# A change to a kernel

A Trainium2 kernel in raw Bass. Each change is traced through the code before it is run; then its result is given, and at the end why.

## The inputs

From the reference program:

~~~python
D_MODEL = 2048
BATCH = 1
SEQ = 256
DEPTH = 2
GRID_W = 64
CTX_LEN = 256
ROPE_THETA = 10000.0
Q_BLOCK = 128
LN_EPS = 1e-6
RMS_EPS = 1e-6
A_HEADS = 8
A_Q_LORA = 768
A_KV_LORA = 512
A_NOPE = 128
A_ROPE = 64
A_V = 128
A_SCALE = (A_NOPE + A_ROPE) ** -0.5
B_HEADS = 8
B_KV_HEADS = 2
B_GROUP = B_HEADS // B_KV_HEADS
B_HEAD_DIM = 128
B_SCALE = B_HEAD_DIM ** -0.5
A_WIDTH = A_HEADS * A_V
B_WIDTH = B_HEADS * B_HEAD_DIM
ATTN_WIDTH = A_WIDTH + B_WIDTH
ATTN_IN = A_Q_LORA + A_KV_LORA + A_ROPE + B_WIDTH + 2 * B_KV_HEADS * B_HEAD_DIM + ATTN_WIDTH
C_EXPAND = 2
C_WIDTH = C_EXPAND * D_MODEL
C_GROUPS = 16
C_GROUP_DIM = C_WIDTH // C_GROUPS
N_EVEN = (DEPTH + 1) // 2
N_ODD = DEPTH // 2
DEEPNORM_ALPHA = (2.0 * DEPTH) ** 0.25
DEEPNORM_BETA = (8.0 * DEPTH) ** -0.25
DEPTH_2 = 1
CHUNK = 64
D_MIX = D_MODEL
D_CONV = D_MIX // 2
D_SSM = D_MIX - D_CONV
CONV_WIDTH = 31
SSM_GROUP = 16
SSM_GROUPS = D_SSM // SSM_GROUP
SSM_STATE = 64
N_MEM = 256
MEM_HEADS = 4
EPS = 1e-6
def setup_inputs(seed=0):
    out = dict(first_inputs(seed))
    for name, value in second_inputs(seed + 1).items():
        if name != "x":
            out[name + "_2"] = value
    return out
def setup_inputs(seed=0):
    import zlib
    import numpy as np
    out = dict(_drawn_inputs(seed))
    spreads = {}
    factors = {'ctx': 7.685,
     'c_ctx': 4.068,
     'ada_b': 8.0,
     'ln_b': 3.04,
     'wq_b': 7.668,
     'q_lora_norm': 8.0,
     'kv_lora_norm': 8.0,
     'wkv_b': 3.464,
     'q_norm_b': 8.0,
     'k_norm_b': 8.0,
     'conv_ln_b_2': 4.048,
     'ssm_lam_re_2': 64.0,
     'norm_mem_g_2': 8.0,
     'mem_norm_g_2': 6.256,
     'norm_ffn_g_2': 8.0,
     'peer_w_q_2': 2.935,
     'peer_keys_2': 2.911,
     'peer_u_2': 3.246,
     'peer_v_2': 2.948}
    for name, (base, spread) in spreads.items():
        noise = np.random.default_rng([zlib.crc32(name.encode()), seed]).standard_normal(out[name].shape)
        drawn = base * np.exp(spread * noise) if base else spread * noise
        out[name] = __import__('jax').numpy.asarray(drawn.astype(out[name].dtype))
    for name, factor in factors.items():
        out[name] = (out[name] * factor).astype(out[name].dtype)
    return out
~~~

## The kernel

This version passes the check below. Parts that the changes do not touch are left out, as marked.

~~~python
from contextlib import ExitStack
import numpy as np
import concourse.bass as bass
from concourse import mybir
F32 = mybir.dt.float32
F32R = mybir.dt.float32r
U32 = mybir.dt.uint32
ACT = mybir.ActivationFunctionType
ALU = mybir.AluOpType
AX_X = mybir.AxisListType.X
P = 128
D = 2048
KD = D // P
SEQ = 256
NT = SEQ // P
EPS = 1e-6
ALPHA = (2.0 * 2) ** 0.25
Q_LORA, KV_LORA, ROPE_A, HEADS, HD = 768, 512, 64, 8, 128
KV_HEADS = 2
A_SCALE = (HD + ROPE_A) ** -0.5
B_SCALE = HD ** -0.5
C_WIDTH, C_GROUPS, C_DIM = 4096, 16, 256
D_CONV, TAPS = 1024, 31
NC = D_CONV // P
# ... lines 25 to 28 left out
PH_TILES = 2
MEM_HEADS, MEM_HD = 4, 512
# ... lines 31 to 34 left out
K1 = 1024
# ... lines 36 to 50 left out
class Signal:
    def __init__(self, c, name, by=1):
        self.c, self.sem, self.by, self.value = c, c.ctx.enter_context(c.nc.semaphore(name)), by, 0
    def after(self, *names):
        self.value += self.by
        for name in names:
            assert name not in self.c.moments, name
            self.c.moments[name] = (self.sem, self.value)
        return self.sem
class Program:
    def __init__(self, c, eng, name):
        self.c, self.eng, self.name, self.passed = c, eng, name, {}
        self.side, self.rate, self.owed = [], 1, 0.0
    def wait_ge(self, *moments):
        for m in moments:
            if m is None:
                continue
            if isinstance(m, Signal):
                sem, value = m.sem, m.value
            else:
                while m not in self.c.moments:
                    self.c.stuck[self.name] = m
                    yield None
                sem, value = self.c.moments[m]
            if self.passed.get(sem.name, 0) < value:
                self.eng.wait_ge(sem, value)
                self.passed[sem.name] = value
    def aside(self, n=None):
        if n is None:
            self.owed += self.rate
            n = int(self.owed)
            self.owed -= n
            if not n:
                return
        left = n or -1
        while self.side and left:
            for step in self.side[0]:
                if step:
                    left -= 1
                    break
                yield None
            else:
                self.side.pop(0)
class Banks:
    def __init__(self, banks):
        self.banks, self.holder, self.next = banks, [None] * len(banks), 0
# ... lines 97 to 99 left out
        self.tiles, self.rate = tiles, rate
        self.K = W.shape[0] // P
        self.blocks = [(n, min(width, n1 - n)) for n in starts or range(n0, n1, width)]
# ... lines 103 to 108 left out
class Core:
    def __init__(self, nc, ctx, I, out):
        self.nc, self.ctx, self.I, self.out = nc, ctx, I, out
        self.moments, self.stuck = {}, {}
# ... lines 113 to 120 left out
        self.arena = self.sb("arena", [P, ARENA])
# ... lines 122 to 130 left out
        self.lin = Banks([self.ps(f"lin{i}") for i in range(4)])
        self.aux = Banks([self.ps(f"aux{i}") for i in range(4)])
        self.bank = {}
        self.ring_in = [Signal(self, f"ring_in{i}", 16) for i in range(2 * RING)]
        self.pe_full = Signal(self, "pe_bank_full")
        self.pe_used = Signal(self, "pe_weights_used")
        self.v_out = Signal(self, "dve_evicted")
        self.v_low = Signal(self, "dve_low_part")
        self.v_step = Signal(self, "dve_step")
        self.v_mod = Signal(self, "dve_modulation")
        self.a_out = Signal(self, "act_evicted")
        self.a_high = Signal(self, "act_high_part")
        self.a_step = Signal(self, "act_step")
# ... lines 144 to 146 left out
        self.mean = self.sb("mean_over_channels", [P, P])
# ... lines 148 to 152 left out
        self.st = self.sb("st", [P, 64])
# ... lines 154 to 171 left out
    def sb(self, name, shape, dt=F32):
        return self.ctx.enter_context(self.nc.sbuf_tensor(name, shape, dt))
    def ps(self, name):
        return self.ctx.enter_context(self.nc.psum_tensor(name, [P, 512], F32))
    def at(self, first, *shape):
        n = 1
        for s in shape:
            n *= s
        assert first + n <= ARENA, (first, shape)
        ap = self.arena[:, first:first + n]
        if len(shape) == 2:
            return ap.rearrange("p (a b) -> p a b", a=shape[0])
        if len(shape) == 3:
            return ap.rearrange("p (a b c) -> p a b c", a=shape[0], b=shape[1])
        return ap
    def at_r(self, first, n):
        self.r_views += 1
        t = self.nc.alloc_sbuf_tensor_at(f"parts{self.r_views}", [P, n], F32R,
                                         offset=self.base + 4 * (RING * SLOT + first))
        return t[:, :]
# ... lines 192 to 197 left out
    def col(self, name, j=None):
        a, w = COLS[name]
        return self.colpack[:, a:a + w] if j is None else self.colpack[:, a + j:a + j + 1]
# ... lines 201 to 231 left out
        program.rate = L.rate
def sp_weights(c, L):
    if L.rate is not None:
        c.sp.rate = L.rate * L.kc / L.every
# ... lines 236 to 245 left out
def pe_bank(c, banks, key):
    i = banks.next
    banks.next = (i + 1) % len(banks.banks)
    if banks.holder[i] is not None:
        yield from c.pe.wait_ge(("free", banks.holder[i]))
    banks.holder[i] = key
    c.bank[key] = banks.banks[i]
    return banks.banks[i]
def pe_rows(c, L, lhs, tiles):
    pe = c.pe
    for n, w in L.blocks:
        banks = {}
        for t in tiles:
            banks[t] = yield from pe_bank(c, c.lin, (L.name, n, t))
        for ch in L.chunks:
# ... lines 261 to 263 left out
            for t in tiles:
# ... lines 265 to 269 left out
                if names:
                    mm.then_inc(c.pe_full.after(*names), 1)
            yield from pe.aside()
def pe_cols(c, L, rhs, ready=lambda ch: ()):
    pe = c.pe
    for n, w in L.blocks:
        banks = {}
        for j in range(0, w // P, 2):
            banks[j] = yield from pe_bank(c, c.lin, (L.name, n, j))
        for ch in L.chunks:
            load = (L.name, n, ch)
            yield from pe.wait_ge(("in", load), *ready(ch))
            wt = c.slot(load, L.kc, w)
            for j in range(w // P):
# ... lines 284 to 290 left out
                if names:
                    mm.then_inc(c.pe_full.after(*names), 1)
            yield from pe.aside()
def v_copy_out(c, key, dst, src):
    yield from c.v.wait_ge(("full", key))
    c.nc.vector.tensor_copy(dst, src()).then_inc(c.v_out.after(("free", key)), 1)
# ... lines 297 to 299 left out
def rows_free(L, tiles, n0=None):
    return [("free", (L.name, n, t)) for n, _ in L.blocks for t in tiles]
def cols_free(L):
    return [("free", (L.name, n, j)) for n, w in L.blocks for j in range(0, w // P, 2)]
def a_high_of_weights(c, L, i):
# ... lines 305 to 313 left out
    c.nc.scalar.copy(c.w_parts[:, q, 0, 0:w], c.slot(load, L.kc, w)[:, k % L.kc, :]).then_inc(
        c.a_high.after(("high", L.name, i)), 1)
def v_low_of_weights(c, L, i):
    n, w = L.blocks[i // L.K]
    k = i % L.K
# ... lines 319 to 321 left out
    yield from c.v.wait_ge(("high", L.name, i))
    names = [("low", L.name, i)] + ([("used", load)] if k % L.kc == L.kc - 1 else [])
    c.nc.vector.tensor_tensor(c.w_parts[:, q, 1, 0:w], c.slot(load, L.kc, w)[:, k % L.kc, :],
                              c.w_parts[:, q, 0, 0:w].bitcast(F32), ALU.subtract).then_inc(c.v_low.after(*names), 1)
def x_slice(x, q):
    return slice(q * 1024, min((q + 1) * 1024, x.shape[1]))
def a_high_of_x(c, name, q, x, hi):
    s = x_slice(x, q)
    c.nc.scalar.copy(hi[:, s], x[:, s]).then_inc(c.a_high.after(("high", name, q)), 1)
def v_low_of_x(c, name, q, x, hi, lo):
    s = x_slice(x, q)
# ... lines 333 to 347 stand in the diff
            if x_turn is not None and i < L.K and k % 4 == 0:
                for part in ((0, 1) if k == 0 else (k // 4 + 1,)):
                    if part < L.K // 4:
                        yield from x_turn(part)
# ... lines 352 to 361 stand in the diff
                    mm.then_inc(c.pe_full.after(*names), 1)
            if k in at:
                yield from at[k](i // L.K)
            if k % L.every == L.every - 1:
                yield from pe.aside()
def pe_split_cols(c, L, x_name, rhs, x_turn=None, before=None, at={}):
    pe = c.pe
    begin(pe, L)
    for n, w in L.blocks:
        if before is not None:
            yield from before(L.blocks.index((n, w)))
        banks = []
        for j in range(0, w // P, 2):
            bank = yield from pe_bank(c, c.lin, (L.name, n, j))
            banks.append(bank)
        for k in range(L.K):
            i = L.blocks.index((n, w)) * L.K + k
            q = c.parts_at["pe"]
            c.parts_at["pe"] = (q + 1) % BUFS
            if x_turn is not None and i < L.K and k % 4 == 0:
                for part in ((0, 1) if k == 0 else (k // 4 + 1,)):
                    if part < L.K // 4:
                        yield from x_turn(part)
            yield from pe.wait_ge(("low", L.name, i), ("low", x_name, k // 4))
            hi, lo = c.w_parts[:, q, 0, 0:w], c.w_parts[:, q, 1, 0:w]
            for j in range(w // P):
                o = banks[j // 2][:, (j % 2) * SEQ:(j % 2 + 1) * SEQ]
                b = slice(j * P, (j + 1) * P)
                c.nc.tensor.matmul(o, hi[:, b], rhs(0, k), start=(k == 0 and j % 2 == 0), stop=False,
                                   skip_group_check=True)
                c.nc.tensor.matmul(o, hi[:, b], rhs(1, k), start=False, stop=False, skip_group_check=True)
                mm = c.nc.tensor.matmul(o, lo[:, b], rhs(0, k), start=False, stop=(k == L.K - 1),
                                        skip_group_check=True)
                names = [("full", (L.name, n, j - 1))] if j % 2 and k == L.K - 1 else []
                names += [("parts_used", (L.name, i))] if j == w // P - 1 else []
                names += [("used", ("parts", L.name))] if j == w // P - 1 and i == L.last else []
                if names:
                    mm.then_inc(c.pe_full.after(*names), 1)
            if k in at:
                yield from at[k](i // L.K)
            if k % L.every == L.every - 1:
                yield from pe.aside()
class Job:
    def __init__(self, L, out, x_part=None, side=(), end=None, at={}):
        self.L, self.out, self.x_part, self.side, self.end, self.at = L, out, x_part, side, end, at
# ... lines 407 to 409 left out
    blocks = [(job, i) for job in jobs for i in range(job.L.last + 1)]
# ... lines 411 to 416 left out
        L = job.L
# ... lines 418 to 430 left out
def v_jobs(c, jobs):
    yield from split(c, c.v, v_low_of_weights, jobs)
def a_jobs(c, jobs):
    yield from split(c, c.a, a_high_of_weights, jobs)
def v_split(c, L, x_part, out):
    yield from v_jobs(c, [Job(L, out, x_part)])
def a_split(c, L, x_part, out):
    yield from a_jobs(c, [Job(L, out, x_part)])
def sp_parts(c):
    c.units, c.parts_after = 2 * RING - 2, c.unit_holder[2 * RING - 2:]
def a_parts(c, first):
    yield from c.a.wait_ge(("in", first))
# ... lines 443 to 449 left out
def pe_turn(c, name, src, nk, nt, ready=()):
    for key, ks in turn_banks(name, nk, nt):
        yield from c.pe.wait_ge(*(ready(ks[0]) if callable(ready) else ready))
        bank = yield from pe_bank(c, c.aux, key)
# ... lines 454 to 459 left out
        mm.then_inc(c.pe_full.after(("full", key)), 1)
def turned(c, key, a, nt, f=P):
    return c.bank[key][0:f, a * nt * P:(a + 1) * nt * P]
def v_turn_out(c, name, dst, nk, nt, gain=None, shift=None, f=P):
    for b, (key, ks) in enumerate(turn_banks(name, nk, nt)):
# ... lines 465 to 475 left out
        ins.then_inc(c.v_out.after(("free", key)), 1)
def a_turn_out(c, name, dst, nk, nt, gain=None, shift=None, f=P):
    for b, (key, ks) in enumerate(turn_banks(name, nk, nt)):
# ... lines 479 to 492 left out
def v_rstd(c, name, dst, src, mul, tmp, free=()):
    v, x, s = c.v, tmp[0], tmp[1]
    vt, step = c.nc.vector.tensor_tensor, c.v_step
    c.nc.vector.tensor_scalar(x, src, mul, EPS, ALU.mult, ALU.add).then_inc(step.after(("variance", name), *free), 1)
    yield from v.wait_ge(("root", name))
    c.nc.vector.reciprocal(dst, s).then_inc(step.after(), 1)
    yield from v.wait_ge(step)
    vt(s, dst, dst, ALU.mult).then_inc(step.after(), 1)
    yield from v.wait_ge(step)
    vt(s, s, x, ALU.mult).then_inc(step.after(), 1)
    yield from v.wait_ge(step)
    c.nc.vector.tensor_scalar(s, s, -0.5, 1.5, ALU.mult, ALU.add).then_inc(step.after(), 1)
    yield from v.wait_ge(step)
    vt(dst, dst, s, ALU.mult).then_inc(step.after(("rstd", name)), 1)
    yield from v.wait_ge(step)
def a_rstd(c, name, tmp):
    yield from c.a.wait_ge(("variance", name))
    c.nc.scalar.activation(tmp[1], tmp[0], ACT.Sqrt).then_inc(c.a_step.after(("root", name)), 1)
# ... lines 511 to 519 left out
def v_layer_norm(c, name, src, dst):
# ... lines 521 to 525 left out
    c.nc.vector.scalar_tensor_tensor(out=c.st[:, 40:41], in0=c.mv[:, 1, 0:1], scalar=-1.0, in1=c.st[:, 1:2],
                                     op0=ALU.mult, op1=ALU.mult).then_inc(c.v_step.after(("bias", name)), 1)
    for n in range(0, D, 512):
        s = slice(n, n + 512)
        c.nc.vector.tensor_scalar(dst(0)[:, s], src(0)[:, s], c.mv[:, 0, 0:1], c.st[:, 0:1],
                                  ALU.subtract, ALU.mult).then_inc(c.v_step.after(("normed", name, 0, n)), 1)
def a_layer_norm(c, name, src, dst):
    yield from a_rstd(c, name, st_tmp(c, NT))
    yield from c.a.wait_ge(("bias", name))
    for n in range(0, D, 512):
        s = slice(n, n + 512)
        c.nc.scalar.activation(dst(1)[:, s], src(1)[:, s], ACT.Identity, bias=c.st[:, 40:41],
                               scale=c.st[:, 1:2]).then_inc(c.a_step.after(("normed", name, 1, n)), 1)
# ... lines 539 to 544 left out
def a_row_squares(c, name, src, tiles=range(NT)):
# ... lines 546 to 548 left out
    c.moments[(name, "squares")] = (c.a_step.sem, c.a_step.value)
def v_rms(c, name, squares, tiles=range(NT)):
# ... lines 551 to 560 left out
def a_rms_rows(c, name, src, dst):
    yield from c.a.wait_ge(("rstd", name))
    for n in range(0, D, 512):
        s = slice(n, n + 512)
        c.nc.scalar.activation(dst(1)[:, s], src(1)[:, s], ACT.Identity,
                               scale=c.st[:, 1:2]).then_inc(c.a_step.after(("normed", name, 1, n)), 1)
# ... lines 567 to 573 left out
        key = ("spread", name, b)
        yield from c.v.wait_ge(("full", key))
        c.nc.vector.tensor_copy(dst[:, b * 512:(b + 1) * 512], c.bank[key][:, :]).then_inc(c.v_out.after(("free", key)), 1)
# ... lines 577 to 580 left out
        key = ("spread", name, b)
        bank = yield from pe_bank(c, c.aux, key)
# ... lines 583 to 589 left out
    return (True for _ in range(n))
def steps(n, program):
    taken = 0
    for step in program:
# ... lines 594 to 623 left out
def v_modulated(c, layer, n):
    key, j = ("mod", layer, n), n // P
    yield from c.v.wait_ge(("full", key))
    m = c.mod[:, layer, j:j + 4, 0]
    scale = D <= n < 2 * D
# ... lines 629 to 637 left out
        key = ("mod", layer, n)
        bank = yield from pe_bank(c, c.aux, key)
# ... lines 640 to 649 left out
    a, act, step = c.a, c.nc.scalar.activation, c.a_step
# ... lines 651 to 656 left out
    act(t1, th, ACT.Sin, scale=0.5).then_inc(step.after(("ph", "sin")), 1)
def v_phases(c):
    v, step, vt, vs = c.v, c.v_step, c.nc.vector.tensor_tensor, c.nc.vector.tensor_scalar
# ... lines 660 to 674 left out
    for part in (p1, p2, p3):
# ... lines 676 to 699 left out
def g_phases(c):
    g, step, pt, copy = c.g, c.g_step, c.nc.gpsimd.tensor_tensor, c.nc.gpsimd.tensor_copy
    dt, x, th, cs, sn, t0, t1, t2 = ph_views(c)
    E, tmp = c.E, c.E_tmp
# ... lines 704 to 706 left out
    for b in range(S_TILES // PH_TILES):
        lo, hi = b * PH_TILES, (b + 1) * PH_TILES
# ... lines 709 to 747 left out
MOD_WIDTH = 1024
# ... lines 749 to 752 left out
class MemoryInputs:
# ... lines 754 to 760 left out
        self.sums = [c.at((12 + 2 * i) * K1, 2, MOD_WIDTH) for i in range(2)]
    def lhs(self, a, k, t):
        return self.parts[a][:, k * SEQ + t * P:k * SEQ + (t + 1) * P]
# ... lines 764 to 779 left out
def pe_beside(c):
    X, steps = c.mem_in, beside_memory()
    due = mod_due(steps, 4)
    for i, s in enumerate(steps):
# ... lines 784 to 793 left out
        if s[0] == "part" and s[3] == 0:
            _, w, q, _ = s
# ... lines 796 to 799 left out
def v_beside(c):
    nc, v, X, steps = c.nc, c.v, c.mem_in, beside_memory()
    due = mod_due(steps, 8)
    for i, s in enumerate(steps):
        if s[0] == "mod":
            _, b, k, w = s
# ... lines 806 to 823 left out
def v_modulated_both(c, b):
    key, j, n = ("mod0", b), b * MOD_WIDTH // P, MOD_WIDTH // P
    yield from c.v.wait_ge(("full", key))
    m, scale = c.mod[:, 0, j:j + n, :], b * MOD_WIDTH >= D
# ... lines 828 to 834 left out
    name, X = INPUTS[w], c.mem_in
# ... lines 836 to 844 left out
    name, X = INPUTS[w], c.mem_in
# ... lines 846 to 854 left out
def a_beside(c):
    nc, a, X = c.nc, c.a, c.mem_in
    for s in beside_memory():
# ... lines 858 to 863 left out
        if s[0] == "part":
            _, w, q, i = s
            name, xT = INPUTS[w], c.attn.xT[w]
            if i < 2:
                key, ks = turn_banks((name, q), 4, NT)[i]
                yield from a.wait_ge(("full", key), *[("modulated", b) for b in range(2 * D // MOD_WIDTH)])
                for j, k in enumerate(ks):
                    k += 4 * q
                    ins = nc.scalar.activation(xT[:, k * SEQ:(k + 1) * SEQ], turned(c, key, j, NT), ACT.Identity,
                                               bias=c.mod[:, 0, k, w:w + 1], scale=c.mod[:, 0, 16 + k, w:w + 1])
# ... lines 874 to 882 left out
    sp.side = [sp_beside(c)]
# ... lines 884 to 886 left out
    sp.owed = 0.0
# ... lines 888 to 892 left out
    pe, X = c.pe, c.mem_in
# ... lines 894 to 898 left out
    pe.side, pe.owed = [pe_beside(c)], 0.0
# ... lines 900 to 905 left out
    v, X = c.v, c.mem_in
# ... lines 907 to 910 left out
    v.side, v.owed = [v_beside(c)], 0.0
# ... lines 912 to 918 left out
    for _ in LK.blocks:
        for _ in LK.chunks:
# ... lines 921 to 927 left out
    a, nc, X = c.a, c.nc, c.mem_in
# ... lines 929 to 939 left out
    a.side, a.owed = [a_beside(c)], 0.0
# ... lines 941 to 946 left out
        for _ in LK.chunks[:-1]:
# ... lines 948 to 991 left out
        self.squares, self.rope_tmp = c.at(24 * K1, 1024), c.at(25 * K1, 2048)
# ... lines 993 to 1036 left out
    sp, X = c.sp, c.attn
    sp.owed = 0.0
    for L in X.lins:
# ... lines 1040 to 1053 left out
    nc, pe, X = c.nc, c.pe, c.attn
    pe.owed = 0.0
# ... lines 1056 to 1062 left out
    for name, src, _, nk, nt, _ in X.turns():
# ... lines 1064 to 1099 left out
        key = ("ka", 2 * g + h)
        bank = yield from pe_bank(c, c.lin, key)
# ... lines 1102 to 1107 left out
        key = ("va", g, t)
        bank = yield from pe_bank(c, c.lin, key)
# ... lines 1110 to 1118 left out
        key = ("scores", h, t)
        bank = yield from pe_bank(c, c.lin, key)
# ... lines 1121 to 1130 left out
        key = ("probT", h, t)
        bank = yield from pe_bank(c, c.aux, key)
# ... lines 1133 to 1138 left out
    key = ("mix", h)
    bank = yield from pe_bank(c, c.aux, key)
# ... lines 1141 to 1146 left out
        mm = c.nc.tensor.matmul(bank[:, 0:SEQ], v, X.probT(n)[:, k, :], start=(k == 0), stop=(k == 3))
    mm.then_inc(c.pe_full.after(("full", key)), 1)
def v_rope(c, x, cos, sin, heads, half, tmp, apart=False):
    vt, step = c.nc.vector.tensor_tensor, c.v_step
# ... lines 1151 to 1153 left out
    S = sin.unsqueeze(1).broadcast_to([P, heads, half])
# ... lines 1155 to 1169 left out
    nc, v, X, step = c.nc, c.v, c.attn, c.v_step
# ... lines 1171 to 1190 left out
    nc, v, X, step = c.nc, c.v, c.attn, c.v_step
# ... lines 1192 to 1217 left out
def v_head_squares(c, x, heads, at, apart=False):
# ... lines 1219 to 1229 left out
def v_head_norm(c, x, heads, g, at, apart=False):
    step = c.v_step
# ... lines 1232 to 1238 left out
def v_rows_tiles(c, L, dst, tiles, ready=()):
# ... lines 1240 to 1246 left out
def a_rows_tiles(c, L, dst, tiles, ready=()):
# ... lines 1248 to 1255 left out
def v_attention(c):
    nc, v, X, step = c.nc, c.v, c.attn, c.v_step
    def z_out(L, ready=()):
        return v_rows_tiles(c, L, X.z_dst(L), range(0, L.tiles, 2), ready)
    def turns():
        for name, _, dst, nk, nt, g in X.turns():
# ... lines 1262 to 1265 left out
    v.owed = 0.0
    yield from v_jobs(c, [
        Job(X.z_q, z_out(X.z_q, MEM_STORED)), Job(X.z_qb, z_out(X.z_qb)),
        Job(X.z_kv, z_out(X.z_kv), side=[steps(Q_STEPS, v_q_norms(c))]), Job(X.z_kvb, z_out(X.z_kvb)),
        Job(X.gate0, nothing, side=[steps(KV_STEPS, v_kv_norms(c))], end=turns), Job(X.gate1, nothing),
# ... lines 1271 to 1300 left out
    low = v_residual_parts(c, c.attn_out.R)
# ... lines 1302 to 1314 left out
    key = ("probT", head(n), 0)
# ... lines 1316 to 1319 left out
    key = ("mix", head(n))
# ... lines 1321 to 1323 left out
def v_scores(c, X, n):
    h = head(n)
    scale = A_SCALE if h < HEADS else B_SCALE
    for t in range(NT):
        key = ("scores", h, t)
# ... lines 1329 to 1344 left out
    a, nc, X = c.a, c.nc, c.attn
# ... lines 1346 to 1355 left out
    a, nc, X = c.a, c.nc, c.attn
# ... lines 1357 to 1367 left out
    c.nc.scalar.activation(junk, x, ACT.Square, accum_out=total).then_inc(c.a_step.after(), 1)
def a_attention(c):
# ... lines 1370 to 1407 left out
    high = a_residual_parts(c, c.attn_out.R)
# ... lines 1409 to 1429 left out
def a_exp(c, X, n):
    h = head(n)
    scale = A_SCALE if h < HEADS else B_SCALE
    yield from c.a.wait_ge(("full", ("probT", head(n - 3), 1)) if n > 2 else None,
                           ("full", ("probT", head(n - 2), 1)) if n == HEADS + 1 else None)
    for t in range(NT):
        tmp = c.sm[:, n % 3, t, :]
# ... lines 1437 to 1440 left out
class Residual:
    def __init__(self, c, L, name, yT, hi, lo, products=None):
        self.L, self.name, self.yT, self.hi, self.lo, self.products = L, name, yT, hi, lo, products
    def lhs(self, a, k, t):
        return (self.hi, self.lo)[a][:, k * SEQ + t * P:k * SEQ + (t + 1) * P]
# ... lines 1446 to 1469 left out
def nothing(*_):
    return iter(())
# ... lines 1472 to 1510 left out
def v_attention_out(c):
    X = c.attn_out
    low, residual = v_residual_parts(c, X.R), v_gated_residual(c, X.R, X.gate_row, X.H, X.H)
# ... lines 1514 to 1519 left out
def a_attention_out(c):
    X = c.attn_out
    high = a_residual_parts(c, X.R)
# ... lines 1523 to 1572 left out
def v_part_turn(c, name, x, hi, lo, gain=None, shift=None):
    def part(q):
# ... lines 1575 to 1579 left out
def a_part_turn(c, name, x, hi, gain=None, shift=None):
    def part(q):
# ... lines 1582 to 1600 left out
def v_transform(c, X):
    v, nc = c.v, c.nc
    low = [None] * 4
    yield from idle(2)
    for b in range(KD // 2):
        q, key = b // 2, ("f_F", b)
        F = X.F[:, q % 2, :]
# ... lines 1608 to 1624 left out
def v_transform_low(c, X, q):
    yield from c.v.wait_ge(("high", "f_F", q))
    F, hi = X.F[:, q % 2, :], X.F_hi[:, q * 1024:(q + 1) * 1024].bitcast(F32)
    halves = lambda ap: ap.rearrange("p (t d) -> p t d", t=2)
    c.nc.vector.tensor_tensor(X.low_part(q), halves(F), halves(hi), ALU.subtract).then_inc(
# ... lines 1630 to 1637 left out
def pe_channels(c, X, b):
    nc = c.nc
    for g in (2 * b, 2 * b + 1):
# ... lines 1641 to 1652 left out
        mm.then_inc(c.pe_full.after(("full", key)), 1)
def a_channels(c, X, g):
    key = ("dft", g)
    yield from c.a.wait_ge(("full", key), ("f_sums", g - 2) if g > 1 else None)
    c.nc.scalar.copy(X.odd[:, g % 2, :], c.bank[key][:, 2 * SIDE + 4:3 * SIDE + 4]).then_inc(c.a_step.after(("f_odd", g)), 1)
def v_channels(c, X, g):
# ... lines 1659 to 1664 left out
    nc.vector.tensor_tensor(Z[:, 2:4, :], even[:, :, 1:SIDE + 1], odd, ALU.add).then_inc(c.v_step.after(("f_sums", g)), 1)
    nc.vector.tensor_tensor(y[:, :, 0:SIDE + 2:SIDE + 1], y[:, :, 0:SIDE + 2:SIDE + 1], even[:, :, 0:SIDE + 2:SIDE + 1],
                            ALU.mult).then_inc(c.v_out.after(("free", key)), 1)
# ... lines 1668 to 1713 left out
def v_fourier(c):
# ... lines 1715 to 1718 left out
    low, last = v_residual_parts(c, X.R), len(X.u_lin.blocks) - 1
# ... lines 1720 to 1734 left out
def a_fourier(c):
# ... lines 1736 to 1742 left out
    part, last = a_residual_parts(c, X.R), len(X.u_lin.blocks) - 1
    a.side, a.owed = [a_transform(c, X)], 0.0
    def gate_out(b):
        yield from a.wait_ge(("low", "f_x", 3), ("low", "f_F", 3) if b == 6 else None)
# ... lines 1747 to 1752 left out
    def high(b):
        yield from a.wait_ge(("f_y", 2 * b), ("f_y", 2 * b + 1))
        yield from part(b)
# ... lines 1756 to 1764 left out
class Mixer:
    def __init__(self, c):
        W = c.I["w_in_2"][0]
        self.lin = Lin("mix_in", W, 0, 3 * D_CONV, kc=4, starts=[2 * D_CONV, 2 * D_CONV + 512, 0, D_CONV, 512, D_CONV + 512],
                       every=1)
        self.glu_lin = Lin("glu", c.I["ssm_glu_w_2"][0], 0, D_CONV, kc=4, every=1)
        self.H = c.at(0, NT, D)
        self.uT = c.at(4 * K1, NC, SEQ)
        self.cpad = c.at(6 * K1, NC, SEQ + PAD)
        self.convT = c.at(9 * K1, NC, SEQ)
        self.ysT = c.at(11 * K1, NC, SEQ)
        self.hn = c.at(17 * K1, NT, D)
        self.x = c.at(21 * K1, KD * SEQ)
        self.hi = c.at_r(13 * K1, KD * SEQ)
        self.lo = [c.at_r(9 * K1, KD * SEQ // 2), c.at_r(27 * K1, KD * SEQ // 2)]
        self.sg = c.at(29 * K1, 2, 512)
        self.ab = [[c.at((17 + 2 * par + i) * K1, S_BATCH, SEQ) for i in range(2)] for par in range(2)]
        self.t1, self.t2 = c.at(21 * K1, S_BATCH, SEQ), c.at(22 * K1, S_BATCH, SEQ)
        self.pre = c.at(23 * K1, 4, 512)
        self.CK = c.at(25 * K1, 2, S_TILES, 32)
        self.C = c.at(6 * K1, 2, S_TILES, 32)
        self.CK_tmp = c.at(11 * K1, 2, S_TILES, 32)
        self.zT = c.at(13 * K1, NC, SEQ)
        self.z_flat = c.at(13 * K1, NC * SEQ)
        self.zs = c.at(15 * K1, NC, SEQ)
        self.zr = [c.at_r(17 * K1, NC * SEQ), c.at_r(19 * K1, NC * SEQ)]
        self.cen = c.at(21 * K1, NC, SEQ)
# ... lines 1792 to 1797 stand in the diff
        return self.lo[q // 2][:, q % 2 * 1024:(q % 2 + 1) * 1024]
    def cols(self, a, k):
        if a == 0:
            return self.hi[:, k * SEQ:(k + 1) * SEQ]
        return self.lo[k // 8][:, k % 8 * SEQ:(k % 8 + 1) * SEQ]
    def z_cols(self, a, k):
        return self.zr[a][:, k * SEQ:(k + 1) * SEQ]
PHASES_IN = ("phase", S_TILES // PH_TILES - 1)
GROUP_NORMS = (("conv_rms", "grp_conv"), ("ssm_rms", "grp_ssm"))
SSM_RATE = 0.3
TAPS_A_STEP = 4
def sp_phases(c, k):
    yield from sp_load(c, ("phases", k), c.phases[k], 2 * S_BATCH, SEQ, units=1, at=4 - k % 2)
def sp_mixer(c):
    X = c.mixer
    L = X.lin
# ... lines 1814 to 1828 left out
def pe_column_sums(c, key, x):
    bank = yield from pe_bank(c, c.aux, key)
    for k in range(NC):
        mm = c.nc.tensor.matmul(bank[:, 0:SEQ], c.mean[:, :], x[:, k, :], start=(k == 0), stop=(k == NC - 1))
    mm.then_inc(c.pe_full.after(("full", key)), 1)
def pe_state_inputs(c, X, k, jj):
# ... lines 1835 to 1841 left out
    mm.then_inc(c.pe_full.after(("full", key), *names), 1)
def pe_states_out(c, X, k):
# ... lines 1844 to 1852 left out
    mm.then_inc(c.pe_full.after(("full", key)), 1)
def pe_ssm(c, X):
    yield from c.pe.wait_ge(("in", "s5_b"), *[("free", (X.lin.name, n, j)) for n, _ in X.lin.blocks[:2] for j in (0, 2)])
# ... lines 1856 to 1876 left out
def pe_conv(c, X, k):
    key = ("conv", k)
    bank = yield from pe_bank(c, c.lin, key)
    yield from c.pe.wait_ge(("cpad", k // 2))
    for tap in range(TAPS):
        yield from c.pe.wait_ge(("tap", k, tap))
        names = [("full", key)] if tap == TAPS - 1 else []
        c.nc.tensor.matmul(bank[:, 0:SEQ], c.diag[:, tap % 4, :], X.cpad[:, k, tap:tap + SEQ], start=(tap == 0),
                           stop=(tap == TAPS - 1)).then_inc(c.pe_full.after(("tap_used", k, tap), *names), 1)
        if (k * TAPS + tap) % TAPS_A_STEP == TAPS_A_STEP - 1:
            yield from c.pe.aside(1)
def pe_mixer(c):
    pe, X = c.pe, c.mixer
    turn = pe_part_turn(c, "mix_x", lambda t: X.hn[:, t, :], normed("mix_x"))
    def begin(b):
        if b == 2:
            pe.side, pe.rate, pe.owed = [pe_ssm(c, X)], SSM_RATE, 0
        return nothing()
    yield from pe_split_cols(c, X.lin, "mix_x", X.cols, turn, begin)
    for k in range(NC):
        yield from pe_conv(c, X, k)
# ... lines 1898 to 1912 stand in the diff
    vt, step = c.nc.vector.tensor_tensor, c.v_step
    kr = c.kap[:, 0, :].unsqueeze(2).broadcast_to([P, S_TILES, 32])
    ki = c.kap[:, 1, :].unsqueeze(2).broadcast_to([P, S_TILES, 32])
    C, CK, x = X.C, X.CK, X.CK_tmp
    yield from c.v.wait_ge(("s5_c", "in"))
    vt(CK[:, 0], C[:, 0], kr, ALU.mult).then_inc(step.after(), 1)
    yield True
    vt(x[:, 0], C[:, 1], ki, ALU.mult).then_inc(step.after(), 1)
    yield True
    vt(CK[:, 1], C[:, 0], ki, ALU.mult).then_inc(step.after(), 1)
# ... lines 1923 to 1926 left out
    vt(CK[:, 0], CK[:, 0], x[:, 0], ALU.subtract).then_inc(step.after(), 1)
    yield True
    vt(CK[:, 1], CK[:, 1], x[:, 1], ALU.add).then_inc(step.after(), 1)
# ... lines 1930 to 1933 left out
def v_ssm(c, X):
    nc, v, vt, step = c.nc, c.v, c.nc.vector.tensor_tensor, c.v_step
    t1, t2 = X.t1, X.t2
    for k in range(NC):
        a, b = X.ab[k % 2]
        load = ("phases", k)
        for jj in range(S_BATCH):
            key = ("bu", k, jj)
            yield from v.wait_ge(("full", key), ("in", load), ("full", ("ys", k - 2)) if k > 1 else None)
            E = c.slot(load, 2 * S_BATCH, SEQ)
# ... lines 1944 to 1951 left out
            vt(a[:, jj, :], tc[:, 0, :], ts[:, 1, :], ALU.add).then_inc(step.after(), 1)
            vt(b[:, jj, :], tc[:, 1, :], ts[:, 0, :], ALU.subtract).then_inc(step.after(), 1)
# ... lines 1954 to 1957 left out
        for x, t in ((a, t1), (b, t2)):
            yield from v.wait_ge(step)
            for jj in range(S_BATCH):
                rho = c.rho[:, k * S_BATCH + jj:k * S_BATCH + jj + 1].broadcast_to([P, SEQ])
                nc.vector.tensor_tensor_scan(t[:, jj, :], rho, x[:, jj, :], 0.0, ALU.mult, ALU.add).then_inc(step.after(), 1)
# ... lines 1963 to 1968 left out
        vt(a, a, b, ALU.subtract).then_inc(step.after(), 1)
# ... lines 1970 to 1974 left out
        vt(b, b, t2, ALU.add).then_inc(step.after(("states", k)), 1)
        yield True
    yield from v_states_out(c, X, NC - 1)
def v_states_out(c, X, k):
    key = ("ys", k)
    yield from c.v.wait_ge(("full", key))
    c.nc.vector.scalar_tensor_tensor(out=X.ysT[:, k, :], in0=X.uT[:, k, :], scalar=c.col("ssm_d", k),
                                     in1=c.bank[key][:, 0:SEQ], op0=ALU.mult, op1=ALU.add).then_inc(
        c.v_out.after(("free", key)), 1)
def v_conv_norm(c, X):
    vt, step, key = c.nc.vector.tensor_tensor, c.v_step, ("sum", "conv_mean")
    yield from c.v.wait_ge(("full", key))
    vt(X.cen, X.convT, over_columns(c.bank[key][:, 0:SEQ]), ALU.subtract).then_inc(step.after("centred", ("free", key)), 1)
    yield True
    yield from v_column_rstd(c, X, "conv_ln")
    yield True
    vt(X.cen, X.cen, over_columns(X.stat[:, 1, :]), ALU.mult).then_inc(step.after("conv_normed"), 1)
    yield True
def v_mixer(c):
# ... lines 1994 to 1997 left out
    def x_part(q):
# ... lines 1999 to 2001 left out
        yield from v.wait_ge(("high", "mix_x", q))
        nc.vector.tensor_tensor(X.lo_part(q), X.x[:, s], X.hi[:, s].bitcast(F32), ALU.subtract).then_inc(
            c.v_low.after(("low", "mix_x", q)), 1)
    def out(b):
# ... lines 2006 to 2016 left out
                cols = X.cpad[:, j:j + 2, PAD:]
                vt(cols, cols, pairs(X.sg[:, i, :]), ALU.mult).then_inc(step.after(("cpad", j // 2)), 1)
        if b == 1:
            yield from v.aside(0)
            c.moments["state_weights_read"] = (step.sem, step.value)
            nc.vector.memset(X.cpad[:, :, 0:PAD], 0.0).then_inc(step.after(), 1)
            v.side, v.rate, v.owed = [v_ssm(c, X)], SSM_RATE, 0
    v.side, v.rate, v.owed = [v_state_weights(c, X)], 0.25, 0
    yield from v_split(c, L, x_part, out)
# ... lines 2026 to 2048 stand in the diff
    yield from v_rstd(c, name, X.stat[:, 1, :], c.bank[key][:, 0:SEQ], 1.0, (X.stat[:, 2, :], X.stat[:, 3, :]),
                      [("free", key)])
def a_mixer(c):
    nc, a, X, step = c.nc, c.a, c.mixer, c.a_step
    L = X.lin
    loaded = Signal(c, "s5_c_in", 16)
    yield from a.wait_ge(("H", "post", 1))
    nc.scalar.activation(c.mean[:, :], c.ones[:, :], ACT.Copy, scale=1.0 / D_CONV).then_inc(step.after("mean"), 1)
    nc.scalar.dma_start(X.C.rearrange("p a b h -> p (a b h)"), c.I["s5_c"]).then_inc(loaded.after(("s5_c", "in")), 16)
    yield from a_row_squares(c, "mix_x", lambda t: X.H[:, t, :])
    yield from a_rstd(c, "mix_x", st_tmp(c, NT))
    yield from a_rms_rows(c, "mix_x", lambda t: X.H[:, t, :], lambda t: X.hn[:, t, :])
    x_part = a_part_turn(c, "mix_x", X.x, X.hi, gain=lambda k: c.col("mix_g", k))
# ... lines 2062 to 2074 left out
    yield from a_split(c, L, x_part, out)
    for k in range(NC):
        for tap in range(TAPS):
            n = k * TAPS + tap
            yield from a.wait_ge(("tap_used", (n - 4) // TAPS, (n - 4) % TAPS) if n > 3 else None)
            nc.scalar.activation(c.diag[:, tap % 4, :], c.ident[:, :], ACT.Copy, scale=c.col("conv_w", n)).then_inc(
                step.after(("tap", k, tap)), 1)
        key = ("conv", k)
        yield from a.wait_ge(("full", key))
        nc.scalar.activation(X.convT[:, k, :], c.bank[key][:, 0:SEQ], ACT.Identity, bias=c.col("conv_b", k)).then_inc(
            c.a_out.after(("free", key)), 1)
    yield from a.wait_ge(("free", ("ys", NC - 1)))
    nc.scalar.activation(X.zT, X.ysT, ACT.Gelu_apprx_tanh).then_inc(step.after("z"), 1)
    yield from a.wait_ge("z")
    def z_part(q):
        a_high_of_x(c, "z", q, X.z_flat, X.zr[0])
# ... lines 2091 to 2114 stand in the diff
    yield True
    yield from a_rstd(c, "conv_ln", (X.stat[:, 2, :], X.stat[:, 3, :]))
    yield True
def v_added_product(c, R, H, before=nothing):
    def x_part(q):
        yield from before(q)
        yield from v_low_of_x(c, R.name, q, R.yT, R.hi, R.lo)
    yield from v_split(c, R.L, x_part, v_add_block(c, R.L, H))
def v_add_block(c, L, H):
    def out(b):
        n, w = L.blocks[b]
        for t in range(NT):
            key = (L.name, n, t)
            yield from c.v.wait_ge(("full", key))
            c.nc.vector.tensor_tensor(H[:, t, n:n + w], H[:, t, n:n + w], c.bank[key][:, 0:w], ALU.add).then_inc(
                c.v_out.after(("free", key)), 1)
    return out
def a_added_product(c, R, H, ready, before=nothing):
    yield from c.a.wait_ge(*ready)
    def x_part(q):
        yield from before(q)
        a_high_of_x(c, R.name, q, R.yT, R.hi)
    yield from a_split(c, R.L, x_part, a_block_squares(c, R.L, H))
    c.moments[(R.name, "squares")] = (c.a_step.sem, c.a_step.value)
def a_block_squares(c, L, H):
    def out(b):
        n, w = L.blocks[b]
        for t in range(NT):
            yield from c.a.wait_ge(("free", (L.name, n, t)))
            yield from a_squares(c, t, n, H[:, t, n:n + w])
    return out
# ... lines 2146 to 2166 left out
def g_memory(c):
    g, X = c.g, c.memory
    values, keys = Signal(c, "mem_values_back", 16), Signal(c, "mem_keys_back", 16)
    yield from g.wait_ge(*MEM_STORED, ("low", "mem_x", 3))
    c.nc.gpsimd.dma_start(X.KT, c.memk).then_inc(keys.after(("keys", "back")), 16)
    c.nc.gpsimd.dma_start(X.VV, c.memv).then_inc(values.after(("values", "back")), 16)
def pe_memory(c):
    nc, pe, X, KH = c.nc, c.pe, c.memory, c.memory.KH
    turn = pe_part_turn(c, "mem_x", lambda t: X.hn[:, t, :], normed("mem_x"))
    def scores(h):
        yield from pe.wait_ge(("keys", "back"), *[("free", (X.q_lin.name, X.q_lin.blocks[h][0], j)) for j in (0, 2)])
# ... lines 2178 to 2183 left out
        mm.then_inc(c.pe_full.after(("full", key)), 1)
    def turn_probs(h):
# ... lines 2186 to 2192 left out
        mm.then_inc(c.pe_full.after(("full", key)), 1)
    def mix(h):
        yield from pe.wait_ge(("free", ("mem_probT", h)), ("values", "back"))
        for j in range(0, KH, 2):
# ... lines 2197 to 2203 left out
            mm.then_inc(c.pe_full.after(("full", key)), 1)
# ... lines 2205 to 2207 left out
def v_memory(c):
# ... lines 2209 to 2212 left out
    tmp = lambda h, t: c.msm[:, h * NT + t, :]
    def largest(h):
        key = ("mem_scores", h)
        yield from v.wait_ge(("full", key))
        for t in range(NT):
            nc.vector.tensor_reduce(tmp(h, t)[:, 0:1], c.bank[key][:, t * SEQ:(t + 1) * SEQ], AX_X, ALU.max).then_inc(
                step.after(("mem_max", h, t)), 1)
        for t in range(NT):
            yield from v.wait_ge(("mem_max", h, t))
            nc.vector.tensor_scalar(tmp(h, t)[:, 1:2], tmp(h, t)[:, 0:1], -MEM_HD ** -0.5, None, ALU.mult).then_inc(
                step.after(("mem_bias", h, t)), 1)
    def normalise(h):
        for t in range(NT):
            yield from v.wait_ge(("mem_exp", h, t))
            nc.vector.reciprocal(tmp(h, t)[:, 3:4], tmp(h, t)[:, 2:3]).then_inc(step.after(), 1)
# ... lines 2228 to 2240 left out
    def low(h):
        yield from v_low_of_x(c, X.R.name, h, X.R.yT, X.R.hi, X.R.lo)
# ... lines 2243 to 2246 left out
def a_memory(c):
# ... lines 2248 to 2251 left out
    tmp = lambda h, t: c.msm[:, h * NT + t, :]
    def exponentials(h):
        key = ("mem_scores", h)
        for t in range(NT):
            yield from a.wait_ge(("mem_bias", h, t))
            names = [("mem_exp", h, t)] + ([("free", key)] if t == NT - 1 else [])
            nc.scalar.activation(X.prob[:, h % 2, t, :], c.bank[key][:, t * SEQ:(t + 1) * SEQ], ACT.Exp,
                                 bias=tmp(h, t)[:, 1:2], scale=MEM_HD ** -0.5, accum_out=tmp(h, t)[:, 2:3]).then_inc(
# ... lines 2260 to 2264 left out
    def high(h):
        yield from a.wait_ge(("free", ("mem_out", h, 0)), ("free", ("mem_out", h, 2)))
        a_high_of_x(c, X.R.name, h, X.R.yT, X.R.hi)
# ... lines 2268 to 2271 left out
    c.moments[(X.R.name, "squares")] = (c.a_step.sem, c.a_step.value)
# ... lines 2273 to 2635 left out
def kernel(**inputs):
# ... lines 2637 to 2687 left out
    half = _np.concatenate([_np.arange(P + 1), _np.arange(C_DIM - 1, P, -1)])
# ... lines 2689 to 2702 left out
~~~

## The check

Each version is built for the chip and then run in the instruction-level simulator with its race detector on. The run must end, and the outputs must be finite and agree with the reference within bounds. A version can fail by a data race, a semaphore race, a deadlock, NaN or inf, wrong values, a read of memory that it has not written, or a refusal by the build. The simulator fills memory that was never written with NaN and refuses most reads of bytes that still belong to an earlier tile.

## Change 1, to the kernel above

~~~diff
--- before.py
+++ after.py
@@ -333,15 +333,17 @@
     yield from c.v.wait_ge(("high", name, q))
     c.nc.vector.tensor_tensor(lo[:, s], x[:, s], hi[:, s].bitcast(F32), ALU.subtract).then_inc(
         c.v_low.after(("low", name, q)), 1)
-def pe_split_rows(c, L, x_names, lhs, x_turn=None, at={}):
+def pe_split_rows(c, L, x_names, lhs, x_turn=None, at={}, sums=1):
     pe = c.pe
     begin(pe, L)
+    part = L.K // sums
     for n, w in L.blocks:
-        banks = []
-        for t in range(L.tiles):
-            bank = yield from pe_bank(c, c.lin, (L.name, n, t))
-            banks.append(bank)
         for k in range(L.K):
+            if k % part == 0:
+                banks, keys = [], [(L.name, n, t) + ((0,) if k + part < L.K else ()) for t in range(L.tiles)]
+                for key in keys:
+                    bank = yield from pe_bank(c, c.lin, key)
+                    banks.append(bank)
             i = L.blocks.index((n, w)) * L.K + k
             q = c.parts_at["pe"]
             c.parts_at["pe"] = (q + 1) % BUFS
@@ -352,10 +354,10 @@
             yield from pe.wait_ge(("low", L.name, i), *[("low", x_name, k // 4) for x_name in x_names])
             hi, lo = c.w_parts[:, q, 0, 0:w], c.w_parts[:, q, 1, 0:w]
             for t in range(L.tiles):
-                c.nc.tensor.matmul(banks[t][:, 0:w], lhs(0, k, t), hi, start=(k == 0), stop=False)
+                c.nc.tensor.matmul(banks[t][:, 0:w], lhs(0, k, t), hi, start=(k % part == 0), stop=False)
                 c.nc.tensor.matmul(banks[t][:, 0:w], lhs(0, k, t), lo, start=False, stop=False)
-                mm = c.nc.tensor.matmul(banks[t][:, 0:w], lhs(1, k, t), hi, start=False, stop=(k == L.K - 1))
-                names = [("full", (L.name, n, t))] if k == L.K - 1 else []
+                mm = c.nc.tensor.matmul(banks[t][:, 0:w], lhs(1, k, t), hi, start=False, stop=(k % part == part - 1))
+                names = [("full", keys[t])] if k % part == part - 1 else []
                 names += [("parts_used", (L.name, i))] if t == L.tiles - 1 else []
                 names += [("used", ("parts", L.name))] if t == L.tiles - 1 and i == L.last else []
                 if names:
@@ -1792,6 +1794,7 @@
         self.tmp = c.at(23 * K1, NC, SEQ)
         self.tmp2 = c.at(27 * K1, NC, SEQ)
         self.stat = c.at(29 * K1, 4, SEQ)
+        self.token = c.st[:, 42:54].rearrange("p (a b t) -> p a b t", a=2, b=3)
         self.L = Lin("w_out_mix", c.I["w_out_2"][0], 0, D)
         self.R = Residual(c, self.L, "y_mix", c.at(9 * K1, KD * SEQ), c.at_r(25 * K1, KD * SEQ), c.at_r(9 * K1, KD * SEQ))
     def lo_part(self, q):
@@ -1898,15 +1901,23 @@
     yield from pe.aside(0)
     yield from pe.wait_ge(("free", ("conv", NC - 1)), "mean")
     yield from pe_column_sums(c, ("sum", "conv_mean"), X.convT)
-    def between(b):
-        if b == 1:
+    def conv_variance(b):
+        if b == 0:
             yield from pe.wait_ge(("squared", "conv_ln"))
             yield from pe_column_sums(c, ("sum", "conv_ln"), X.tmp)
-    yield from pe_split_cols(c, X.glu_lin, "z", X.z_cols, None, between)
-    for (name, _), tmp in zip(GROUP_NORMS, (X.tmp, X.tmp2)):
-        yield from pe.wait_ge(("squared", name))
-        yield from pe_column_sums(c, ("sum", name), tmp)
-    yield from pe_split_rows(c, X.L, (X.R.name,), X.R.lhs)
+    yield from pe_split_cols(c, X.glu_lin, "z", X.z_cols, at={3: conv_variance})
+    first = lambda f: lambda b: nothing() if b else f
+    yield from pe_split_rows(c, X.L, (X.R.name,), X.R.lhs, sums=2,
+                             at={3: first(pe_row_sums(c, "conv_rms", X.tmp)), 11: first(pe_row_sums(c, "ssm_rms", X.tmp2))})
+def pe_row_sums(c, name, x):
+    key = ("sum", name)
+    bank = yield from pe_bank(c, c.aux, key)
+    yield from c.pe.wait_ge(("squared", name))
+    for t in range(NT):
+        for k in range(NC):
+            mm = c.nc.tensor.matmul(bank[:, t:t + 1], x[:, k, t * P:(t + 1) * P], c.mean[:, 0:1], start=(k == 0),
+                                    stop=(k == NC - 1))
+    mm.then_inc(c.pe_full.after(("full", key)), 1)
 def over_columns(row):
     return row.unsqueeze(1).broadcast_to([P, NC, SEQ])
 def v_state_weights(c, X):
@@ -2026,23 +2037,36 @@
     yield from v.aside(0)
     def z_part(q):
         yield from v_low_of_x(c, "z", q, X.z_flat, X.zr[0], X.zr[1])
-    v.side, v.rate, v.owed = [v_conv_norm(c, X)], 0.25, 0
-    yield from v_split(c, X.glu_lin, z_part, nothing)
-    yield from v.aside(0)
-    yield from v.wait_ge(*cols_free(X.glu_lin))
-    vt(X.ysT, X.zT, X.zs, ALU.mult).then_inc(step.after("gated"), 1)
-    yield from v_group_norm(c, X, *GROUP_NORMS[0], X.convT)
-    def second_half(q):
-        if q == 2:
-            yield from v_group_norm(c, X, *GROUP_NORMS[1], X.ysT)
-    yield from v_added_product(c, X.R, X.H, second_half)
-def v_group_norm(c, X, name, g, x):
-    yield from v_column_rstd(c, X, name)
-    for k in range(NC):
-        c.nc.vector.scalar_tensor_tensor(out=x[:, k, :], in0=x[:, k, :], scalar=c.col(g, k), in1=X.stat[:, 1, :],
-                                         op0=ALU.mult, op1=ALU.mult).then_inc(
-            c.v_step.after(*([("scaled", name)] if k == NC - 1 else [])), 1)
-    yield from c.v.wait_ge(c.v_step)
+    v.side, v.rate, v.owed = [v_conv_norm(c, X)], 0.5, 0
+    def gated():
+        yield from v.wait_ge(*cols_free(X.glu_lin))
+        vt(X.ysT, X.zT, X.zs, ALU.mult).then_inc(step.after("gated"), 1)
+    def low(q):
+        R, (_, g) = X.R, GROUP_NORMS[q // 2]
+        yield from v.wait_ge(("high", R.name, q))
+        for k in range(4 * q, 4 * q + 4):
+            s = slice(k * SEQ, (k + 1) * SEQ)
+            nc.vector.scalar_tensor_tensor(out=R.lo[:, s], in0=R.yT[:, s], scalar=c.col(g, k % NC), in1=R.hi[:, s].bitcast(F32),
+                                           op0=ALU.mult, op1=ALU.subtract).then_inc(
+                c.v_low.after(*([("low", R.name, q)] if k % 4 == 3 else [])), 1)
+    def add(b, half):
+        n, w = X.L.blocks[b]
+        if b == 0:
+            name, key = GROUP_NORMS[half][0], ("sum", GROUP_NORMS[half][0])
+            yield from v.wait_ge(("full", key))
+            yield from v_rstd(c, name, X.token[:, half, 0, :], c.bank[key][:, 0:NT], 1.0,
+                              (X.token[:, half, 1, :], X.token[:, half, 2, :]), [("free", key)])
+        for t in range(NT):
+            key = (X.L.name, n, t) + ((0,) if half == 0 else ())
+            yield from v.wait_ge(("full", key), ("free", (X.L.name, n, t, 0)) if half else None)
+            nc.vector.scalar_tensor_tensor(out=X.H[:, t, n:n + w], in0=c.bank[key][:, 0:w], scalar=X.token[:, half, 0, t:t + 1],
+                                           in1=X.H[:, t, n:n + w], op0=ALU.mult, op1=ALU.add).then_inc(
+                c.v_out.after(("free", key)), 1)
+    first = lambda f: lambda b: nothing() if b else f()
+    yield from v_jobs(c, [
+        Job(X.glu_lin, nothing, z_part, end=gated),
+        Job(X.L, lambda b: add(b, 1), at={0: first(lambda: low(0)), 2: first(lambda: low(1)), 5: first(lambda: low(2)),
+                                          7: first(lambda: low(3)), 9: lambda b: add(b, 0)})])
 def v_column_rstd(c, X, name):
     key = ("sum", name)
     yield from c.v.wait_ge(("full", key))
@@ -2091,24 +2115,35 @@
         return nothing()
     def glu_out(b):
         yield from a_cols_act(c, X.glu_lin, lambda j: X.zs[:, j:j + 2, :], ACT.Sigmoid)(b)
-    a.side, a.rate, a.owed = [a_conv_norm(c, X)], 0.25, 0
-    yield from a_split(c, X.glu_lin, z_part, glu_out)
-    yield from a.aside(0)
-    yield from a.wait_ge("conv_normed")
-    for k in range(NC):
-        nc.scalar.activation(X.convT[:, k, :], X.cen[:, k, :], ACT.Silu, bias=c.col("conv_ln_b", k),
-                             scale=c.col("conv_ln_g", k)).then_inc(
-            step.after(*(["conv_silu"] if k == NC - 1 else [])), 1)
-    yield from a.wait_ge("conv_silu", ("full", ("sum", "conv_ln")))
-    nc.scalar.activation(X.tmp, X.convT, ACT.Square).then_inc(step.after(("squared", "conv_rms")), 1)
-    yield from a.wait_ge("gated")
-    nc.scalar.activation(X.tmp2, X.ysT, ACT.Square).then_inc(step.after(("squared", "ssm_rms")), 1)
-    yield from a_rstd(c, "conv_rms", (X.stat[:, 2, :], X.stat[:, 3, :]))
-    def second_half(q):
-        if q == 2:
-            yield from a_rstd(c, "ssm_rms", (X.stat[:, 2, :], X.stat[:, 3, :]))
-            yield from a.wait_ge(("scaled", "ssm_rms"))
-    yield from a_added_product(c, X.R, X.H, [("scaled", "conv_rms")], second_half)
+    def conv_silu():
+        yield from a.aside(0)
+        yield from a.wait_ge("conv_normed")
+        for k in range(NC):
+            nc.scalar.activation(X.convT[:, k, :], X.cen[:, k, :], ACT.Silu, bias=c.col("conv_ln_b", k),
+                                 scale=c.col("conv_ln_g", k)).then_inc(
+                step.after(*(["conv_silu"] if k == NC - 1 else [])), 1)
+    def high(q):
+        R, (_, g) = X.R, GROUP_NORMS[q // 2]
+        yield from a.wait_ge("conv_silu" if q < 2 else "gated")
+        for k in range(4 * q, 4 * q + 4):
+            s = slice(k * SEQ, (k + 1) * SEQ)
+            nc.scalar.activation(R.hi[:, s], R.yT[:, s], ACT.Copy, scale=c.col(g, k % NC)).then_inc(
+                c.a_high.after(*([("high", R.name, q)] if k % 4 == 3 else [])), 1)
+    def squared(name, x, tmp, ready):
+        yield from a.wait_ge(ready, ("full", ("sum", "conv_ln")))
+        nc.scalar.activation(tmp, x, ACT.Square).then_inc(step.after(("squared", name)), 1)
+    def roots(half):
+        name = GROUP_NORMS[half][0]
+        yield from a_rstd(c, name, (X.token[:, half, 1, :], X.token[:, half, 2, :]))
+    first = lambda f: lambda b: nothing() if b else f()
+    a.side, a.rate, a.owed = [a_conv_norm(c, X)], 0.5, 0
+    yield from a_jobs(c, [
+        Job(X.glu_lin, glu_out, z_part, end=conv_silu),
+        Job(X.L, a_block_squares(c, X.L, X.H), at={
+            0: first(lambda: high(0)), 1: first(lambda: high(1)),
+            2: first(lambda: squared("conv_rms", X.convT, X.tmp, "conv_silu")), 4: first(lambda: high(2)), 6: first(lambda: high(3)),
+            7: first(lambda: squared("ssm_rms", X.ysT, X.tmp2, "gated")), 9: first(lambda: roots(0)), 15: first(lambda: roots(1))})])
+    c.moments[(X.R.name, "squares")] = (c.a_step.sem, c.a_step.value)
 def a_conv_norm(c, X):
     yield from c.a.wait_ge("centred")
     c.nc.scalar.activation(X.tmp, X.cen, ACT.Square).then_inc(c.a_step.after(("squared", "conv_ln")), 1)
~~~

### Trace

1. Hunks in order.
- Hunk 1, `pe_split_rows`: a `sums` parameter, so K is cut into groups. Banks are taken per group under keys `(L.name, n, t, 0)` and `(L.name, n, t)`, from `c.lin`.
- Hunk 2: `start`/`stop` and the "full" names follow the group.
- Hunk 3, `Mixer`: `token`, a view of `c.st[:, 42:54]`. The context lines keep `tmp`, `tmp2`, `stat` and `R` as they were.
- Hunk 4, `pe_mixer`: the variance sum moves inside the glu product at k=3. New `pe_row_sums` at k=3 and k=11 of block 0, in `c.aux` banks.
- Hunk 5, `v_mixer`: `v_group_norm` goes. `low(q)`, `add(b, half)` and `gated` come as callbacks of two jobs.
- Hunk 6, `a_mixer`: `high(q)`, `squared`, `roots` as callbacks. The old waits on `("scaled", ...)` go.

2. Hunks 1 and 2: are the groups right? K is D_MIX/P = 16 and `sums=2`, so `part` = 8. At k=0, `k + part` = 8 < 16, so the keys end in `(0,)`. At k=7, `7 % 8 == 7` stops and posts "full" on them. At k=8, 16 < 16 is false and the plain keys are taken; k=15 posts them. With NT = 2 tiles a block takes 4 lin banks, and `pe_bank` waits for "free" of the previous holder. For `sums=1`, `part` = `L.K`, so other callers see the old schedule. Each group begins with `start` in its own bank, which matches the Trainium skill's PSUM page on `first_mm` for the first matmul of a group. Sound.

3. Hunk 3: `token` has 12 columns, 2·3·2, and 42..53 lies within `[P, 64]`. `st` column 40 is used by the layer norm. Any other users of 42..53 would be in lines left out. Writers before readers: `v_rstd` writes `x`, ACT writes `s`, then `dst` is written, then `add` reads `token[:, half, 0, t:t+1]`. Written before read.

4. `pe_row_sums`: stationary `x[:, k, 128 columns]`, moving `c.mean[:, 0:1]`, output `[P, 1]`. For t=0, k runs 0..7 and the group ends; then t=1 starts in the same bank. Its `start` clears the bits, not the data, and group t=0 adds nothing later, so the two columns survive. `start`, `stop` and the "full" post are placed correctly. `X.tmp` and `X.tmp2` must hold the squares by then: `wait_ge(("squared", name))`.

5. Addresses, in units of K1 = 1024 floats. `convT` is 9..11 and `ysT` is 11..13. `R.yT = c.at(9 * K1, 4096)` is 9..13, that is `convT` followed by `ysT`. `R.hi = c.at_r(25 * K1, 4096)` is 25..29. `R.lo = c.at_r(9 * K1, 4096)` is 9..13. `tmp` is 23..25, `tmp2 = c.at(27 * K1, NC, SEQ)` is 27..29. So `lo` lies on `yT`, and `tmp2` lies on the second half of `hi` (columns 2048..4095, k = 8..15). The mapping of `at_r` onto the arena is the one by which `hi`/`lo` views are placed in the rest of the class.

6. Question: who orders the read of `convT` by the squares against the in-place write of `lo`? On ACT: at step 0 `high(0)`, at step 1 `high(1)`, at step 2 `squared("conv_rms", X.convT, X.tmp, "conv_silu")`. That last instruction reads all of 9..11. On DVE: at step 0 `low(0)`, with the single wait `("high", R.name, 0)`. It writes `R.lo[:, 0:1024]`, address 9..10, as `yT*g - hi`. Its release comes from the fourth activation of `high(0)`, before `high(1)` and before the squares on the ACT queue. Nothing in `low` waits for `("squared", "conv_rms")`.

7. Could the reverse order exist, squares after `low(0)`? `squared` waits for `"conv_silu"` and `("full", ("sum", "conv_ln"))`, both earlier than `low(0)`. The ACT weight copies between steps 0 and 2 wait on lines left out (buffer reuse by `parts_used`); even if they implied such an order, the squares would then be of the low parts, giving a wrong norm. In neither case are the right squares assured. As printed, ACT reads and DVE writes 9..10 with no order. In the old code both squares came first, through `("variance")`, then `("scaled", "conv_rms")`, before any high part; those waits were removed with `v_group_norm`.

8. Second half: `high(2)` at ACT step 4, `high(3)` at step 6, `squared("ssm_rms", X.ysT, X.tmp2, "gated")` at step 7. `low(2)` at DVE step 5 waits only for `("high", R.name, 2)` and writes 11..12, part of `ysT`. The same unordered pair of accesses appears.

9. Also `tmp2` is 27..29, while `high(2)` and `high(3)` have just written `R.hi[:, 2048:4096]`, the same bytes. The squares overwrite the high parts. `low(2)` and `low(3)` on DVE read `R.hi[:, s]` there, waiting only for "high". PE reads `lhs(0, k, t)` for k = 8..15 in every block, and at k = 8 of block 0 its waits, for `("low", L.name, 8)` and `("low", R.name, 2)`, say nothing of the squares. So ACT writes bytes that DVE and PE read without an order, and every later block would use squares as high parts: certain wrong numbers as well.

10. Cycles: `add(b, 0)` at DVE step 9 needs "full" of the first group, done at PE k=7 with weights 0..7, and ACT `roots(0)` at its step 9 needs the variance that DVE posts there. That chain runs forward. `roots(1)` at ACT step 15 needs DVE to reach `out(0)`, after low weight 15, which needs ACT's high weight 15. Whether a callback runs before or after its weight in `split` stands in lines left out; in the printed PE loops `at[k]` comes after the matmuls. No cycle follows from the printed text.

11. Operand rules: `scalar_tensor_tensor` in `add` has one PSUM input and an SBUF `in1`, and a `[P, 1]` scalar, legal on DVE. `low` has two SBUF tensors at partition 0, same quadrant. The ACT Copy with a `[P, 1]` scale has a form already used for `c.diag`. No refusal is seen here.

12. Weighing. Normalising after the product is sound algebra, and banks and keys agree. The faults are the aliases: `lo` over `yT` against the squares, met first at `low(0)` and `squared("conv_rms")`, and `tmp2` over `R.hi`, met next. Wrong values would follow too, but the race detector meets the unordered pair first. A deadlock at `roots(1)` stays possible only through unseen lines. The forecast is a data race.

Verdict before the run: it fails with a data race (chance of passing: 4 in 100).

### Result

The version failed with a data race.

~~~text
RaceCondition: Single-core race (core 0)
WRITE(parts23_72) without proper synchronization with prior op READ(arena) which is Activation instruction #1459, but this WRITE is only synchronized with Activation instructions through #1458.
Prior Instruction I-20978 : ACT Activation out=[dt.float32@arena_set+23552:[[30720, 128], [1, 2048]]] in=[dt.float32@arena_set+9216:[[30720, 128], [1, 2048]], 0, 1, 0] func=ActivationFunctionType.Square  update:S[act_step]++1
Current Instruction I-21010 : DVE TensorScalarPtr out=[dt.float32r@parts23_72_set+1024:[[4096, 128], [1, 256]]] in=[dt.float32@arena_set+10240:[[30720, 128], [1, 256]], dt.float32@colpack_sb_set+182:[[578, 128], [1, 1]], dt.float32@parts22_71_set+1024:[[4096, 128], [1, 256]]] op0=AluOpType.mult reverse0=False op1=AluOpType.subtract reverse1=False apply_transpose=False is_tensor_scalar_addr=False is_scalar_tensor_tensor=True is_tensor_tensor_scan=False negate_second_output=False  update:S[dve_low_part]++1
  Fi
~~~

## Trying a fix

Step 6 found the fault. Activation #1459 is the conv square, reading from 9216; the refused write, `parts23_72` at +1024 (address 10240), is `low(1)` at k=4, not the forecast `low(0)`. Separate `lo` cures both halves; step 9's `tmp2` must move too.

~~~diff
--- before.py
+++ after.py
@@ -1793,9 +1793,9 @@
         self.cen = c.at(21 * K1, NC, SEQ)
         self.tmp = c.at(23 * K1, NC, SEQ)
-        self.tmp2 = c.at(27 * K1, NC, SEQ)
+        self.tmp2 = c.at(21 * K1, NC, SEQ)
         self.stat = c.at(29 * K1, 4, SEQ)
         self.token = c.st[:, 42:54].rearrange("p (a b t) -> p a b t", a=2, b=3)
         self.L = Lin("w_out_mix", c.I["w_out_2"][0], 0, D)
-        self.R = Residual(c, self.L, "y_mix", c.at(9 * K1, KD * SEQ), c.at_r(25 * K1, KD * SEQ), c.at_r(9 * K1, KD * SEQ))
+        self.R = Residual(c, self.L, "y_mix", c.at(9 * K1, KD * SEQ), c.at_r(25 * K1, KD * SEQ), c.at_r(13 * K1, KD * SEQ))
     def lo_part(self, q):
         return self.lo[q // 2][:, q % 2 * 1024:(q % 2 + 1) * 1024]
@@ -2044,5 +2044,5 @@
     def low(q):
         R, (_, g) = X.R, GROUP_NORMS[q // 2]
-        yield from v.wait_ge(("high", R.name, q))
+        yield from v.wait_ge(("high", R.name, q), "gated")
         for k in range(4 * q, 4 * q + 4):
             s = slice(k * SEQ, (k + 1) * SEQ)
~~~

`lo` now takes 13..17 K1, where `zT` and `zs` die at "gated", so nothing overwrites `yT`. `tmp2` takes 21..23, where `cen` dies at "conv_silu", so `hi` stays whole. "gated" likely precedes `low(0)` in the DVE program, as "conv_silu" must precede `high(0)` on ACT for the build to pass. Risks left: other users of `token` columns 42..53, of `tmp2`, or of 13..17 in left-out lines. A pass is likely. Chance of passing: 80 in 100.

The patched version passed the check.

The pass confirms that the race is gone, on the simulator and not on a chip. The patch cures the fault: the sources stay whole until the squares have read them, and the normalisation after the product stays. It gives up the in-place low parts. The guess about left-out lines, that "gated" comes before `low(0)`, held, since the build was not stuck. No run tested the `tmp2` hunk or the added wait alone.

## Why change 1 failed

The rule that decides the case comes from the code and the message: a write must be ordered after every earlier read by another engine of the bytes that it replaces, by a wait for that read or for something ordered after it. A wait for an earlier instruction on the reader's engine is not enough.

In the passing kernel `lo` had the same address. There both squares preceded every high part on ACT, and `a_rstd` with `("scaled", "conv_rms")` stood before `high`. The change removed that protection.

The numbers on a chip could be wrong: the Trainium skill's architecture page calls unsynchronised access by independent engines a real hazard, and the squares could read low parts.

The trace in hindsight. Step 6 decided it: the reader, the alias and the missing wait in `low` hold. Step 12 is false in "met first at `low(0)`": the write refused was that of `low(1)`. Step 7 says too much in "those waits were removed": the waits on `("scaled", ...)` are gone, but the wait for `("variance", name)` is still in `a_rstd`, which `roots` now calls after the high parts. Whether `low(0)` is ordered with the squares, perhaps through buffer reuse, rests on left-out lines, as step 7 allowed.

The second fault of step 9 follows from the code, though no message reported it: `tmp2` at 27..29 is `R.hi[:, 2048:4096]`. The patched version does not have it.

Steps 3 and 10 left open any other users of `st` columns 42..53 and a cycle at `roots(1)`. The patched version keeps both parts unchanged and passed, so the simulator check met no fault in either.

To carry over. When a change moves a read or a write, or removes a wait, list the buffers that share bytes, and check that each write is ordered after every read that still needs the old bytes, directly or through a chain of waits.
